# A change to a kernel

A Trainium2 kernel in raw Bass for eight cores. Each change is traced through the code before it is run; then its result is given, and at the end why.

## The inputs

From the reference program:

~~~python
D_MODEL = 2048
BATCH = 4
SEQ = 4096
DEPTH = 1
POOL_WIDTH = D_MODEL // 2
POOL_WINDOWS = (2, 4, 8, 16)
N_POOL_GROUPS = len(POOL_WINDOWS)
POOL_GROUP = POOL_WIDTH // N_POOL_GROUPS
CONV_WIDTH = D_MODEL // 2
CONV_KERNEL = 31
D_FF = ((8 * D_MODEL // 3 + 255) // 256) * 256
N_BRANCHES = 2
IN_WIDTH = POOL_WIDTH + 2 * CONV_WIDTH + N_BRANCHES * D_MODEL
FFN_RESIDUAL_WEIGHT = 0.5
EPS = 1e-6
kernel_name = "gated_pool_conformer_macaron_block"
def setup_inputs(seed: int = 0) -> dict:
    key = jax.random.key(seed)
    ks = jax.random.split(key, 24)
    f32 = jnp.float32
    def nrm(k, shape, fan_in, scale=1.0):
        return (jax.random.normal(k, shape, f32) * (scale * fan_in ** -0.5)).astype(f32)
    def gain(k, shape):
        return (1.0 + 0.02 * jax.random.normal(k, shape, f32)).astype(f32)
    L = DEPTH
    return {
        "x": jax.random.normal(ks[0], (BATCH, SEQ, D_MODEL), f32),
        "ffn1_norm": gain(ks[1], (L, D_MODEL)),
        "ffn1_w_in": nrm(ks[2], (L, D_MODEL, 2 * D_FF), D_MODEL),
        "ffn1_w_out": nrm(ks[3], (L, D_FF, D_MODEL), D_FF),
        "mix_norm": gain(ks[4], (L, D_MODEL)),
        "w_in": nrm(ks[5], (L, D_MODEL, IN_WIDTH), D_MODEL),
        "b_in": (0.02 * jax.random.normal(ks[6], (L, IN_WIDTH), f32)).astype(f32),
        "pool_w_grp": nrm(ks[7], (L, N_POOL_GROUPS, POOL_GROUP, POOL_GROUP), POOL_GROUP),
        "pool_scale": gain(ks[8], (L, POOL_WIDTH)),
        "pool_w_proj": nrm(ks[9], (L, POOL_WIDTH, D_MODEL), POOL_WIDTH),
        "conv_dw": nrm(ks[10], (L, CONV_KERNEL, CONV_WIDTH), CONV_KERNEL),
        "conv_b": (0.02 * jax.random.normal(ks[11], (L, CONV_WIDTH), f32)).astype(f32),
        "conv_ln_g": gain(ks[12], (L, CONV_WIDTH)),
        "conv_ln_b": (0.02 * jax.random.normal(ks[13], (L, CONV_WIDTH), f32)).astype(f32),
        "conv_w_proj": nrm(ks[14], (L, CONV_WIDTH, D_MODEL), CONV_WIDTH),
        "w_out": nrm(ks[15], (L, D_MODEL, D_MODEL), D_MODEL),
        "ffn2_norm": gain(ks[16], (L, D_MODEL)),
        "ffn2_w_in": nrm(ks[17], (L, D_MODEL, 2 * D_FF), D_MODEL),
        "ffn2_w_out": nrm(ks[18], (L, D_FF, D_MODEL), D_FF),
        "final_norm": gain(ks[19], (D_MODEL,)),
    }
~~~

## The kernel

This version passes the check below. Parts that the changes do not touch are left out, as marked.

~~~python
from contextlib import ExitStack
import numpy as np
import concourse.bass as bass
import concourse.mybir as mybir
from concourse.bass_utils import run_bass_kernel_spmd
F32 = mybir.dt.float32
BF16 = mybir.dt.bfloat16
AF = mybir.ActivationFunctionType
ALU = mybir.AluOpType
D = 2048
DFF = 5632
NKD = D // 128
NKF = DFF // 128
SEQ = 4096
BATCH = 4
TOK_CORE = 2048
T = 1024
HALO = 32
WCOL = T + HALO
NT = TOK_CORE // T
POOLW = 1024
CONVW = 1024
KCONV = 31
INW = POOLW + 2 * CONVW + 2 * D
EPS = 1e-6
RING = 4
NBANK = 8
PE, ACT, DVE, POOL, SP = "tensor", "scalar", "vector", "gpsimd", "sync"
ENGS = (PE, ACT, DVE, POOL, SP)
# ... lines 30 to 32 left out
C_NF = C_N3 + NKD
C_BIN = C_NF + NKD
C_PSC = C_BIN + INW // 128
C_CVB = C_PSC + 8
C_LNG = C_CVB + 8
C_LNB = C_LNG + 8
C_CVK = C_LNB + 8
C_MASK = C_CVK + 8 * KCONV
C_EPS = C_MASK + 1
C_INVC = C_EPS + 1
NCST = C_INVC + 4 * HALO
class Buf:
    __slots__ = ("name", "w", "r")
    def __init__(self, name):
        self.name = name
        self.w = None
        self.r = []
class Prog:
    def __init__(self, nc, stack, dry=False):
        self.nc = nc
        self.stack = stack
        self.dry = dry
        self.q = {e: [] for e in ENGS}
        self.sems = {}
        self.cnt = {}
        self.seen = {e: {} for e in ENGS}
        for e in ENGS:
            self.newsem(e)
        self.n_ops = 0
    def newsem(self, key):
        if not self.dry:
            self.sems[key] = self.stack.enter_context(self.nc.semaphore("s_" + str(key)))
        self.cnt[key] = 0
        return key
    def _deps(self, eng, reads, writes):
        need = {}
        def add(tok, raw):
            if tok is None:
                return
            key, val, teng = tok
            if teng == eng and key == eng and eng == PE:
                return
            if need.get(key, 0) < val:
                need[key] = val
# ... lines 77 to 83 left out
        for key, val in need.items():
# ... lines 85 to 87 left out
        return out
    def op(self, eng, fn, reads=(), writes=(), semkey=None, incval=1):
        if self.dry:
            return None
        waits = self._deps(eng, reads, writes)
        key = semkey if semkey is not None else eng
        self.cnt[key] += incval
        tok = (key, self.cnt[key], eng)
        sems = self.sems
        sem = sems[key]
        def emit(e, waits=waits, fn=fn, sem=sem, incval=incval):
            for k, v in waits:
                e.wait_ge(sems[k], v)
            fn(e).then_inc(sem, incval)
        self.q[eng].append(emit)
        self.n_ops += 1
        for b in writes:
            b.w = tok
            b.r = []
        for b in reads:
            b.r.append(tok)
        return tok
    def wait_for(self, eng, bufs):
        if self.dry:
            return
        waits = self._deps(eng, bufs, ())
        sems = self.sems
        def emit(e, waits=waits):
            for k, v in waits:
                e.wait_ge(sems[k], v)
        self.q[eng].append(emit)
    def emit_all(self):
        with self.nc.Block() as block:
            for ename in ENGS:
                lst = self.q[ename]
                if not lst:
                    continue
                def body(e, lst=lst):
                    for f in lst:
                        f(e)
                getattr(block, ename)(body)
THIRDS = [(0, 352), (352, 704), (704, 1056)]
HALVES = [(32, 544), (544, 1056)]
PG = 528
NPG = NKF
class WStream:
    def __init__(self, P, ring):
        self.P = P
        self.ring = ring
        self.n = 0
        self.bufs = [Buf(f"ring{i}") for i in range(RING)]
        self.semk = [P.newsem(f"ring{i}") for i in range(RING)]
        self.early = []
    def get(self, wt, k0, nk, c0, gate=()):
        if self.early:
            return self.early.pop(0)
        s = self.n % RING
        self.n += 1
        src = wt[k0 * 128:(k0 + nk) * 128, c0:c0 + 256].rearrange("(kc p) c -> p kc c", p=128)
        dst = self.ring[s]
        self.P.op(POOL, lambda e, dst=dst, src=src, nk=nk: e.dma_start(out=dst[:, 0:nk, :], in_=src),
                  reads=list(gate), writes=[self.bufs[s]], semkey=self.semk[s], incval=16)
        return s
def emit_program(nc, st, dr):
    P = Prog(nc, st)
    def sb(name, shape, dt):
        return st.enter_context(nc.sbuf_tensor(name, shape, dt))
    H = sb("H", [128, NKD, WCOL], BF16)
    BIG = sb("BIG", [128, NPG * PG], F32)
    SG = sb("SG", [128, 8 * PG], F32)
    CST = sb("CST", [128, NCST], F32)
    ONES = sb("ONES", [128, 128], F32)
    NTMP = 4
    TMP = [sb(f"TMP{i}", [128, WCOL], F32) for i in range(NTMP)]
    RS = sb("RS", [128, WCOL], F32)
    ACC = sb("ACC", [128, WCOL], F32)
    ACC2 = sb("ACC2", [128, WCOL], F32)
    GH = sb("GH", [128, 8, HALO], F32)
    UH = sb("UH", [128, 8, 16], F32)
    ring = [sb(f"ring{i}", [128, 16, 256], BF16) for i in range(RING)]
    banks = [st.enter_context(nc.psum_tensor(f"bank{i}", [128, 512], F32)) for i in range(NBANK)]
    W = WStream(P, ring)
    ACTB = BIG[:].bitcast(BF16).rearrange("p (c w) -> p c w", w=WCOL)
    GC = BIG[:, 0:20 * PG].rearrange("p (c w) -> p c w", w=WCOL)
    SGBF = SG[:].bitcast(BF16).rearrange("p (c w) -> p c w", w=WCOL)
    XS = SG[:].rearrange("p (c w) -> p c w", w=WCOL)
    XHV = H[:].rearrange("p c w -> p (c w)").bitcast(F32).rearrange("p (c w) -> p c w", w=WCOL)
    BIGX = BIG[:].rearrange("p (c w) -> p c w", w=WCOL)
# ... lines 176 to 179 left out
    b_CST, b_ONES = Buf("CST"), Buf("ONES")
    SEGB = [0, 352, 368, 512, 544, 704, 880, 1024, 1056]
    b_RSs = [Buf(f"RS{q}") for q in range(len(SEGB) - 1)]
    b_ACCs = [Buf(f"ACCs{q}") for q in range(len(SEGB) - 1)]
    b_ACC2, b_GH, b_UH = Buf("ACC2"), Buf("GH"), Buf("UH")
    b_ACC = b_ACCs
    b_bank = [Buf(f"bank{i}") for i in range(NBANK)]
    def seg(bufs, lo, hi):
        return [b for q, b in enumerate(bufs) if SEGB[q] < hi and SEGB[q + 1] > lo]
    def rsb(lo, hi):
        return seg(b_RSs, lo, hi)
    def gcb(s):
        return [pg[2 * s], pg[2 * s + 1]]
    def xsb(s):
        return [sgp[2 * s], sgp[2 * s + 1]]
    def merged(j):
        return ACTB[:, 20 + j, :]
    def pld(j):
        return ACTB[:, 36 + j, :]
    def sgb(j):
        return SGBF[:, j, :] if j < 8 else ACTB[:, 28 + j, :]
    def sgb_b(j):
        return [sgp[j]] if j < 8 else [pg[28 + j]]
    def uslot(s):
        return BIG[:, (20 + 4 * s) * PG:(24 + 4 * s) * PG].rearrange("p (c w) -> p c w", w=WCOL)
    def uslot_b(s):
        return pg[20 + 4 * s:24 + 4 * s]
    def ptile(s):
        return BIG[:, (28 + 4 * s) * PG:(32 + 4 * s) * PG].rearrange("p (c w) -> p c w", w=WCOL)
    def ptile_b(s):
        return pg[28 + 4 * s:32 + 4 * s]
    CNPG = [12, 13, 14, 15, 16, 17, 18, 19]
    CSLOT = [8, 9, 0, 1, 2, 3, 4, 5]
    state = {"bank": 0, "tmp": 0, "pe": 0.0, "tm": (0.0, 0.0)}
    held = set()
    def nbank():
        i = state["bank"]
        while i in held:
            i = (i + 1) % NBANK
        state["bank"] = (i + 1) % NBANK
        return i
    def ntmp():
        i = state["tmp"]
        state["tmp"] = (i + 1) % NTMP
        return i
    def cst(c):
        return CST[:, c:c + 1]
    def tl(pieces, i):
        if len(pieces) == 3:
            return pieces[i]
        return (i * 528, i * 528 + 512)
    def tlb(t, pieces, i):
        if len(pieces) == 3:
            return b_T[t][2 * i:2 * i + 2]
        return b_T[t][3 * i:3 * i + 3]
    P.op(SP, lambda e: e.dma_start(out=CST[:], in_=dr["cst"]), writes=[b_CST], semkey=P.newsem("cload"), incval=16)
    P.op(DVE, lambda e: e.memset(ONES[:], 1.0), writes=[b_ONES])
    xT, outT = dr["xT"], dr["outT"]
    dx = {k: [Buf(f"{k}_{j}") for j in range(NKD)] for k in ("x2", "x3", "x4")}
    b_out = [Buf(f"out{j}") for j in range(NKD)]
    sem_slot = {}
    def slot_sem(kind, s):
        if (kind, s) not in sem_slot:
            sem_slot[(kind, s)] = P.newsem(f"{kind}{s}")
        return sem_slot[(kind, s)]
    def load(dst, dst_b, src, src_b, key):
        P.op(SP, lambda e: e.dma_start(out=dst, in_=src), reads=src_b, writes=dst_b, semkey=key, incval=16)
    def rows(t, j):
        return t[j * 128:(j + 1) * 128, :]
    def mm_group(dsts, s, kb, nk, nkc, m, rhs, pieces):
        def mm(e):
            ins = None
            for kc in range(nk):
                k = kb + kc
                for (lo, hi), d in zip(pieces, dsts):
                    ins = e.matmul(banks[d][:, 0:hi - lo], ring[s][:, kc, m * 128:(m + 1) * 128], rhs(k)[:, lo:hi],
                                   start=(k == 0), stop=(k == nkc - 1))
            return ins
        return mm
    def proj(wt, nkc, c0, rhs, rb, pieces, stream=False, order=None, mid=None):
        dst = [[nbank() for _ in pieces] for m in range(2)]
        step = sum(max(hi - lo, 60) / 2400.0 + 0.0022 for lo, hi in pieces)
        for kb in range(0, nkc, 16):
            nk = min(16, nkc - kb)
            s = W.get(wt, kb, nk, c0)
            if stream:
                ks = order if order is not None else list(range(nk))
                for q, kc in enumerate(ks):
                    def mm(e, s=s, kc=kc, q=q):
                        ins = None
                        for m in range(2):
                            for (lo, hi), d in zip(pieces, dst[m]):
                                ins = e.matmul(banks[d][:, 0:hi - lo], ring[s][:, kc, m * 128:(m + 1) * 128],
                                               rhs(kc)[:, lo:hi], start=(q == 0), stop=(q == nkc - 1))
                        return ins
                    P.op(PE, mm, reads=[W.bufs[s]] + rb(kc), writes=[b_bank[d] for m in range(2) for d in dst[m]])
                    if mid is not None and q in mid:
                        mid[q](dst)
                state["pe"] += 2 * nk * step
                state["tm"] = (state["pe"], state["pe"])
            else:
                deps = [b for k in range(kb, kb + nk) for b in rb(k)]
                tm = []
                for m in range(2):
                    P.op(PE, mm_group(dst[m], s, kb, nk, nkc, m, rhs, pieces), reads=[W.bufs[s]] + deps,
                         writes=[b_bank[d] for d in dst[m]])
                    state["pe"] += nk * step
                    tm.append(state["pe"])
                state["tm"] = tuple(tm)
        return dst
    def rhs_H(k):
        return H[:, k, :]
    def hb(k):
        return [b_H[k]]
    class Finish:
        def __init__(self, acc, b_acc, n, dst, b_dst, lo0):
            self.acc, self.b_acc, self.n, self.dst, self.b_dst, self.lo0 = acc, b_acc, n, dst, b_dst, lo0
            self.at = []
        def mm(self, lo, hi, bnk, off):
            P.op(PE, lambda e: e.matmul(banks[bnk][:, off:off + hi - lo], ONES[:], self.acc[:, lo:hi],
                                        start=True, stop=True),
                 reads=self.b_acc + [b_ONES], writes=[b_bank[bnk]])
            self.at.append((lo, hi, bnk, off))
        def main(self):
            if self.lo0 == 0:
                pcs = [(0, 512), (512, 1024)]
            else:
                pcs = HALVES
            for lo, hi in pcs:
                self.mm(lo, hi, nbank(), 0)
        def rest(self, bnk):
            if self.lo0 == 0:
                self.mm(1024, 1056, bnk, 352)
        def root(self, p0, p1):
            cuts = [0, 352, 512, 704, 1024, 1056] if self.lo0 == 0 else [32, 288, 544, 800, 1056]
            for lo, hi in zip(cuts, cuts[1:]) if p0 == self.lo0 else ():
                a, z, bnk, off = next(q for q in self.at if q[0] <= lo and hi <= q[1])
                b_d = seg(self.b_dst, lo, hi)
                P.op(ACT, lambda e, lo=lo, hi=hi, bnk=bnk, o=off + lo - a: e.activation(
                    out=self.dst[:, lo:hi], in_=banks[bnk][:, o:o + hi - lo], func=AF.Sqrt, bias=cst(C_EPS),
                    scale=1.0 / self.n), reads=[b_bank[bnk], b_CST], writes=b_d + ([b_bank[bnk]] if off else []))
            for lo, hi in zip(cuts, cuts[1:]):
                if lo < p0 or hi > p1:
                    continue
                b_d = seg(self.b_dst, lo, hi)
                P.op(DVE, lambda e, lo=lo, hi=hi: e.reciprocal(out=self.dst[:, lo:hi], in_=self.dst[:, lo:hi]),
                     reads=b_d, writes=b_d)
    def stats_rs(acc, b_acc, lo):
        f = Finish(acc, b_acc, D, RS, b_RSs, lo)
        return {11: lambda dst: f.main(), 15: lambda dst: f.rest(dst[0][0])}, f.root
    class Stats:
        def __init__(self, acc, b_acc, lo, cg):
            self.acc, self.b_acc, self.lo, self.cg = acc, b_acc, lo, cg
            self.k = 0
            self.first = None
            self.pend = []
        def flush(self):
# ... lines 337 to 350 left out
            self.pend = []
        def feed(self, j, x, xb, h_dve=False):
            lo = self.lo
            n = WCOL - lo
            t = ntmp()
            P.op(ACT, lambda e: e.activation(out=TMP[t][:, 0:n], in_=x[:, lo:WCOL], func=AF.Square),
                 reads=xb, writes=b_T[t])
            if self.cg is not None:
                cg = self.cg + j
                if h_dve:
                    P.op(DVE, lambda e: e.tensor_scalar(out=H[:, j, lo:WCOL], in0=x[:, lo:WCOL], scalar1=cst(cg),
                                                        scalar2=None, op0=ALU.mult),
                         reads=xb + [b_CST], writes=[b_H[j]])
                else:
                    P.op(ACT, lambda e: e.activation(out=H[:, j, lo:WCOL], in_=x[:, lo:WCOL], func=AF.Copy,
                                                     scale=cst(cg)), reads=xb + [b_CST], writes=[b_H[j]])
            self.pend.append(t)
    def ffn_in(w_in, pieces, stats0, hooks):
        for b in range(NKF // 2):
            dg = proj(w_in, NKD, b * 256, rhs_H, hb, pieces, stream=(b == 0), mid=stats0[0] if b == 0 else None)
            ts = [ntmp(), ntmp()]
            if b == 0:
                work = [(m, i) for i in range(len(pieces)) for m in range(2)]
            else:
                work = [(m, i) for m in range(2) for i in range(len(pieces))]
            for m, i in work:
                lo, hi = pieces[i]
                if b == 0 and m == 0:
                    stats0[1](lo, hi)
                a, z = tl(pieces, i)
                t = ts[m]
                tb = tlb(t, pieces, i)
                P.op(DVE, lambda e, t=t, a=a, z=z, lo=lo, hi=hi, d=dg[m][i]: e.tensor_tensor(
                    out=TMP[t][:, a:z], in0=banks[d][:, 0:hi - lo], in1=RS[:, lo:hi], op=ALU.mult),
                    reads=[b_bank[dg[m][i]]] + rsb(lo, hi), writes=tb)
                P.op(ACT, lambda e, t=t, a=a, z=z: e.activation(out=TMP[t][:, a:z], in_=TMP[t][:, a:z], func=AF.Silu),
                     reads=tb, writes=tb)
            du = proj(w_in, NKD, DFF + b * 256, rhs_H, hb, pieces)
            for m in range(2):
                for i in range(len(pieces)):
                    lo, hi = pieces[i]
                    a, z = tl(pieces, i)
                    t = ts[m]
                    tb = tlb(t, pieces, i)
                    P.op(DVE, lambda e, t=t, a=a, z=z, lo=lo, hi=hi, d=du[m][i]: e.tensor_tensor(
                        out=TMP[t][:, a:z], in0=banks[d][:, 0:hi - lo], in1=TMP[t][:, a:z], op=ALU.mult),
                        reads=[b_bank[du[m][i]]] + tb, writes=tb)
                for i in range(len(pieces)):
                    lo, hi = pieces[i]
                    a, z = tl(pieces, i)
                    t = ts[m]
                    tb = tlb(t, pieces, i)
                    j = 2 * b + m
                    P.op(DVE, lambda e, t=t, a=a, z=z, lo=lo, hi=hi, j=j: e.tensor_tensor(
                        out=ACTB[:, j, lo:hi], in0=TMP[t][:, a:z], in1=RS[:, lo:hi], op=ALU.mult),
                        reads=tb + rsb(lo, hi), writes=[pg[j]])
            if b in hooks:
                hooks[b]()
    def out_stage(wt, nkc, rhs, rb, pieces, scale, home, x_load, x_store, stats, side=None, ahead=4, stream=False):
        lo = pieces[0][0]
        for cb in range(NKD // 2):
            dy = proj(wt, nkc, cb * 256, rhs, rb, pieces, stream=stream and cb == 0)
            stats.flush()
            for m in range(2):
                j = 2 * cb + m
                x, xb, _ = home(j)
                for i, (a, z) in enumerate(pieces):
                    P.op(DVE, lambda e, x=x, a=a, z=z, d=dy[m][i]: e.scalar_tensor_tensor(
                        out=x[:, a:z], in0=banks[d][:, 0:z - a], scalar=scale, in1=x[:, a:z],
                        op0=ALU.mult, op1=ALU.add), reads=[b_bank[dy[m][i]]] + xb, writes=xb)
                stats.feed(j, x, xb)
            for m in range(2):
                x_store(2 * cb + m)
            for m in range(2):
                if 2 * cb + m + ahead < NKD:
                    x_load(2 * cb + m + ahead)
            if side is not None:
                side(cb)
        stats.flush()
    def store_to(name, home, lo=HALO):
        def f(j):
            x, xb, key = home(j)
            P.op(SP, lambda e: e.dma_start(out=rows(dr[name], j)[:, lo:WCOL], in_=x[:, lo:WCOL]), reads=xb,
                 writes=[dx[name][j]], semkey=slot_sem("st_", key), incval=16)
        return f
    def load_from(name, home, lo=HALO):
        def f(j):
            x, xb, key = home(j)
            load(x[:, lo:WCOL], xb, rows(dr[name], j)[:, lo:WCOL], [dx[name][j]], slot_sem("ld_", key))
        return f
    def load_input(ti, home, late=()):
        def f(j):
            x, xb, key = home(j)
            if ti == 0:
                load(x[:, 0:WCOL], xb, xT[j * 128:(j + 1) * 128, 0:WCOL], list(late), slot_sem("ld_", key))
            else:
                c0 = HALO + ti * T
                load(x[:, HALO:WCOL], xb, xT[j * 128:(j + 1) * 128, c0:c0 + T], [], slot_sem("ld_", key))
        return f
    def home4(j):
        s = j % 4
        return XS[:, s, :], xsb(s), f"xs{s}"
    def home2(base):
        def f(j):
            s = base + j % 2
            return XS[:, s, :], xsb(s), f"xs{s}"
        return f
    def home_last(j):
        if 4 <= j < 12:
            c = j - 4
            return XHV[:, c, :], [b_H[2 * c], b_H[2 * c + 1]], f"xh{c}"
        if j < 4:
            x, xb = [(RS[:], b_RSs), (ACC2[:], [b_ACC2]), (TMP[2][:], b_T[2]), (TMP[3][:], b_T[3])][j]
            return x, xb, f"xl{j}"
        s = j % 4
        return XS[:, s, :], xsb(s), f"xs{s}"
    def home_big(j):
        return BIGX[:, j, :], [pg[2 * j], pg[2 * j + 1]], f"xb{j}"
    def home_x2(j):
        if j >= 12:
            return home4(j)
        return BIGX[:, 10 + j, :], [pg[20 + 2 * j], pg[21 + 2 * j]], f"xb{10 + j}"
    def mixer(ti, pieces, stats0):
        first = ti == 0
        lo0 = pieces[0][0]
        cv = {"n": 0, "ready": 0, "t": 0.0}
        state["pe"] = 0.0
        def conv_op():
            q = cv["n"]
            cv["n"] += 1
            pr, r = divmod(q, 2 * KCONV)
            i, jj = divmod(r, 2)
            j = 2 * pr + jj
            g, c = GC[:, j, :], GC[:, CSLOT[j], :]
            gb, cb_ = gcb(j), gcb(CSLOT[j])
            if i == 0:
                P.op(DVE, lambda e: e.tensor_scalar(
                    out=c[:, HALO:WCOL], in0=g[:, 2:2 + T], scalar1=cst(C_CVK + j * KCONV), scalar2=cst(C_CVB + j),
                    op0=ALU.mult, op1=ALU.add), reads=gb + [b_CST], writes=cb_)
            else:
                P.op(DVE, lambda e: e.scalar_tensor_tensor(
                    out=c[:, HALO:WCOL], in0=g[:, 2 + i:2 + i + T], scalar=cst(C_CVK + j * KCONV + i),
                    in1=c[:, HALO:WCOL], op0=ALU.mult, op1=ALU.add), reads=gb + cb_ + [b_CST], writes=cb_)
        def until(t):
            while cv["n"] < 2 * KCONV * cv["ready"] and cv["t"] + 1.3 <= t + 0.6:
                conv_op()
                cv["t"] += 1.3
            cv["t"] = max(cv["t"], t)
        def dve(cost, t):
            until(t)
            cv["t"] += cost
        def sig(b_out, out, d, n, cbias):
            P.op(ACT, lambda e: e.activation(out=out, in_=banks[d][:, 0:n], func=AF.Sigmoid, bias=cst(cbias)),
                 reads=[b_bank[d], b_CST], writes=b_out)
# ... lines 505 to 507 left out
        ORD = [12, 13, 14, 15] + list(range(12))
        for b in range(4):
# ... lines 510 to 512 left out
            if b == 0:
                cv["t"] = state["pe"] + 2.0
                work = [(m, i) for i in range(len(pieces)) for m in range(2)]
            else:
                work = [(m, i) for m in range(2) for i in range(len(pieces))]
            for m, i in work:
                j = 2 * b + m
                lo, hi = pieces[i]
                if b == 0 and m == 0:
                    stats0[1](lo, hi)
                if b < 2:
                    dve(0.66, tm[m])
                    P.op(DVE, lambda e, j=j, lo=lo, hi=hi, d=da[m][i]: e.tensor_tensor(
                        out=GC[:, j, lo:hi], in0=banks[d][:, 0:hi - lo], in1=RS[:, lo:hi], op=ALU.mult),
                        reads=[b_bank[da[m][i]]] + rsb(lo, hi), writes=gcb(j))
                else:
                    P.op(ACT, lambda e, j=j, lo=lo, hi=hi, d=da[m][i]: e.activation(
                        out=GC[:, j, lo:hi], in_=banks[d][:, 0:hi - lo], func=AF.Identity, bias=cst(C_BIN + 8 + j)),
                        reads=[b_bank[da[m][i]], b_CST], writes=gcb(j))
            dg = proj(dr["w_in"], NKD, POOLW + CONVW + b * 256, rhs_H, hb, pieces, stream=(b == 1),
                      order=ORD if b == 1 else None)
            tm = state["tm"]
            def normalise(ks):
                for k in ks:
                    x, xb, _ = home_x2(k)
                    dve(1.28, tm[0] - 13.0)
                    P.op(DVE, lambda e, x=x, k=k: e.scalar_tensor_tensor(
                        out=H[:, k, lo0:WCOL], in0=x[:, lo0:WCOL], scalar=cst(C_N2 + k), in1=RS[:, lo0:WCOL],
                        op0=ALU.mult, op1=ALU.mult), reads=xb + rsb(lo0, WCOL) + [b_CST], writes=[b_H[k]])
# ... lines 542 to 583 left out
        def pool_windows(gi, t0):
# ... lines 585 to 601 left out
            PL = ACTB[:, 36 + j0:38 + j0, :]
# ... lines 603 to 618 left out
        def pool_mix(gi):
            j0 = 2 * gi
            wt = dr["pool_w_grp"]
            dm = proj(wt[gi * 256:(gi + 1) * 256, :], 2, 0, lambda k: pld(j0 + k), lambda k: [pg[36 + j0 + k]], HALVES)
            for m in range(2):
                for i, (lo, hi) in enumerate(HALVES):
                    P.op(ACT, lambda e, m=m, lo=lo, hi=hi, d=dm[m][i]: e.activation(
                        out=pld(j0 + m)[:, lo:hi], in_=banks[d][:, 0:hi - lo], func=AF.Copy, scale=cst(C_PSC + j0 + m)),
                        reads=[b_bank[dm[m][i]], b_CST], writes=[pg[36 + j0 + m]])
# ... lines 628 to 650 left out
        def gate_a(cb):
            dga = proj(dr["w_in"], NKD, POOLW + 2 * CONVW + cb * 256, rhs_H, hb, HALVES)
            ts = [ntmp(), ntmp()]
            for m in range(2):
                j = 2 * cb + m
                for i, (lo, hi) in enumerate(HALVES):
                    a, z = tl(HALVES, i)
                    sig(tlb(ts[m], HALVES, i), TMP[ts[m]][:, a:z], dga[m][i], hi - lo, C_BIN + 24 + j)
            return ts
        ts_next = gate_a(0)
        pool_mix(3)
        for cb in range(8):
# ... lines 663 to 675 left out
        bk = None
        def cc(j):
            return GC[:, CSLOT[j], :]
        def ccb(j):
            return gcb(CSLOT[j])
        def mean_mm(js):
            for i, (lo, hi) in enumerate(HALVES):
                for j in js:
                    src, srcb = (ACC, b_ACCs) if j < 0 else (cc(j), ccb(j))
                    P.op(PE, lambda e, j=j, lo=lo, hi=hi, d=bk[i], src=src: e.matmul(
                        banks[d][:], ONES[:], src[:, lo:hi], start=(j < 0), stop=(j == 7)),
                         reads=srcb + [b_ONES], writes=[b_bank[bk[i]]])
        def presum(j):
            a, ab = (cc(0), ccb(0)) if j == 1 else (ACC, b_ACCs)
            P.op(POOL, lambda e: e.tensor_tensor(out=ACC[:, HALO:WCOL], in0=a[:, HALO:WCOL], in1=cc(j)[:, HALO:WCOL],
                                                 op=ALU.add), reads=ab + ccb(j), writes=b_ACCs)
        def gate_b(cb, m, dgb):
            j = 2 * cb + m
            for i, (lo, hi) in enumerate(HALVES):
                sig(sgb_b(j), sgb(j)[:, lo:hi], dgb[m][i], hi - lo, C_BIN + 40 + j)
        for cb in range(7):
            dgb = proj(dr["w_in"], NKD, POOLW + 2 * CONVW + D + cb * 256, rhs_H, hb, HALVES)
            for m in range(2):
                gate_b(cb, m, dgb)
            if cb == 4:
                until(1e9)
            if cb == 5:
                for j in range(1, 6):
                    presum(j)
        assert cv["n"] == 8 * KCONV
        bk = [nbank(), nbank()]
        held.update(bk)
        mean_mm((-1, 6, 7))
        sq = [nbank(), nbank()]
        held.update(sq)
        b_ch = [[Buf(f"lnc{j}_{i}") for i in range(2)] for j in range(8)]
        s_gb = W.get(dr["w_in"], 0, NKD, POOLW + 2 * CONVW + D + 7 * 256)
        s_bb = [W.get(dr["conv_w_proj"], 0, 8, q * 256) for q in range(3)]
        dgb = [[nbank() for _ in HALVES] for m in range(2)]
        def gb7(m):
            P.op(PE, mm_group(dgb[m], s_gb, 0, NKD, NKD, m, rhs_H, HALVES),
                 reads=[W.bufs[s_gb]] + b_H, writes=[b_bank[d] for d in dgb[m]])
        def centre(i):
            lo, hi = HALVES[i]
            for j in range(8):
                P.op(DVE, lambda e, j=j: e.scalar_tensor_tensor(
                    out=cc(j)[:, lo:hi], in0=banks[bk[i]][:], scalar=-1.0 / CONVW, in1=cc(j)[:, lo:hi],
                    op0=ALU.mult, op1=ALU.add), reads=[b_bank[bk[i]]] + ccb(j), writes=[b_ch[j][i]])
        tsq = []
        def square(i, j):
            lo, hi = HALVES[i]
            if j % 2 == 0:
                tsq.append(ntmp())
            t = tsq[-1]
            a, z = tl(HALVES, j % 2)
            tb = tlb(t, HALVES, j % 2)
            P.op(ACT, lambda e: e.activation(out=TMP[t][:, a:z], in_=cc(j)[:, lo:hi], func=AF.Square),
                 reads=[b_ch[j][i]], writes=tb)
            return t, a, z, tb
        def pairs(at):
            for j in range(0, 8, 2):
                (t, a, z, tb), (t2, a2, z2, tb2) = at[j], at[j + 1]
                P.op(POOL, lambda e, t=t, a=a, z=z, t2=t2, a2=a2, z2=z2: e.tensor_tensor(
                    out=TMP[t][:, a:z], in0=TMP[t][:, a:z], in1=TMP[t2][:, a2:z2], op=ALU.add), reads=tb + tb2, writes=tb)
        def sumsq(i, at):
            for j in range(0, 8, 2):
                t, a, z, tb = at[j]
                P.op(PE, lambda e, t=t, a=a, z=z, j=j: e.matmul(banks[sq[i]][:], ONES[:], TMP[t][:, a:z],
                                                               start=(j == 0), stop=(j == 6)),
                     reads=tb + [b_ONES], writes=[b_bank[sq[i]]])
        def root_act(i):
            lo, hi = HALVES[i]
            for lo in (lo, lo + 256):
                P.op(ACT, lambda e, lo=lo, o=lo - HALVES[i][0]: e.activation(
                    out=ACC[:, lo:lo + 256], in_=banks[sq[i]][:, o:o + 256], func=AF.Sqrt, bias=cst(C_EPS),
                    scale=1.0 / CONVW), reads=[b_bank[sq[i]], b_CST], writes=seg(b_ACCs, lo, lo + 256))
        def scale(i):
            lo, hi = HALVES[i]
            for q in (lo, lo + 256):
                b_d = seg(b_ACCs, q, q + 256)
                P.op(DVE, lambda e, q=q: e.reciprocal(out=ACC[:, q:q + 256], in_=ACC[:, q:q + 256]), reads=b_d, writes=b_d)
            for j in range(8):
                P.op(DVE, lambda e, j=j: e.tensor_tensor(out=cc(j)[:, lo:hi], in0=cc(j)[:, lo:hi], in1=ACC[:, lo:hi],
                                                         op=ALU.mult),
                     reads=[b_ch[j][i]] + seg(b_ACCs, lo, hi), writes=[b_ch[j][i]])
        CNV = [ACTB[:, 12 + j, :] for j in range(4)]
        CNV += [ACC2[:].bitcast(BF16)[:, q * WCOL:(q + 1) * WCOL] for q in range(2)]
        CNV += [RS[:].bitcast(BF16)[:, q * WCOL:(q + 1) * WCOL] for q in range(2)]
        b_own = [[pg[12 + j]] for j in range(4)] + [[b_ACC2]] * 2 + [b_RSs] * 2
        b_cn = [[Buf(f"cn{j}_{i}") for i in range(2)] for j in range(8)]
        def silu(i):
            lo, hi = HALVES[i]
            for j in range(8):
                P.op(ACT, lambda e, j=j: e.activation(out=CNV[j][:, lo:hi], in_=cc(j)[:, lo:hi], func=AF.Silu,
                                                      bias=cst(C_LNB + j), scale=cst(C_LNG + j)),
                     reads=[b_ch[j][i], b_CST] + ccb(j), writes=[b_cn[j][i]] + (b_own[j] if i == 0 and j in (0, 1, 2, 3, 4, 6) else []))
# ... lines 772 to 775 left out
        centre(1)
        gate_b(7, 0, dgb)
        sumsq(0, at0)
        at1 = [square(1, j) for j in range(8)]
        pairs(at1)
        gb7(1)
        root_act(0)
        scale(0)
        silu(0)
        sumsq(1, at1)
        root_act(1)
        scale(1)
        silu(1)
        gate_b(7, 1, dgb)
        held.clear()
        def bb_mm(s, cb, i, m):
            lo, hi = HALVES[i]
            d = nbank()
            def mm(e):
                ins = None
                for k in range(8):
                    ins = e.matmul(banks[d][:], ring[s][:, k, m * 128:(m + 1) * 128], CNV[k][:, lo:hi],
                                   start=(k == 0), stop=(k == 7))
                return ins
            P.op(PE, mm, reads=[W.bufs[s]] + [b_cn[k][i] for k in range(8)] + cn_all, writes=[b_bank[d]])
            return d
        def bb_out(cb, i, m, d):
            lo, hi = HALVES[i]
            j = 2 * cb + m
            t = ntmp()
            a, z = tl(HALVES, i)
            tb = tlb(t, HALVES, i)
            P.op(DVE, lambda e: e.tensor_tensor(out=TMP[t][:, a:z], in0=banks[d][:], in1=sgb(j)[:, lo:hi], op=ALU.mult),
                 reads=[b_bank[d]] + sgb_b(j), writes=tb)
            P.op(DVE, lambda e: e.tensor_tensor(out=merged(j)[:, lo:hi], in0=TMP[t][:, a:z], in1=merged(j)[:, lo:hi],
                                                op=ALU.add), reads=tb + [pg[20 + j]], writes=[pg[20 + j]])
        cn_all = [b for q in (0, 1, 2, 3) for b in [pg[12 + q]]] + [b_ACC2] + b_RSs
        for c0 in (0, 4):
            ss = (s_bb if c0 == 0 else []) + [W.get(dr["conv_w_proj"], 0, 8, (c0 + q) * 256)
                                              for q in range(3 if c0 == 0 else 0, 4)]
            order = [(q, i, m) for i in range(2) for q in range(4) for m in range(2)] if c0 == 0 else \
                [(q, i, m) for q in range(4) for m in range(2) for i in range(2)]
            for q, i, m in order:
                bb_out(c0 + q, i, m, bb_mm(ss[q], c0 + q, i, m))
        ld = load_from("x2", home4)
        for j in range(4):
            ld(j)
        sx = Stats(ACC, b_ACC, HALO, C_N3)
        out_stage(dr["w_out"], NKD, merged, lambda k: [pg[20 + k]], HALVES, 1.0, home4, ld, store_to("x3", home4), sx,
                  stream=True)
    def acts(k):
        return ACTB[:, k, :]
    def acts_b(k):
        return [pg[k]]
    def last_out(wt, ti):
        PA, PB = (HALO, 704), (704, WCOL)
# ... lines 832 to 836 left out
        def otmp():
            t = cnt["t"]
            cnt["t"] = 1 - t
            return t
# ... lines 841 to 852 left out
        def evict(j, ps, lo, hi, d):
            x, xb, _ = home_last(j)
            P.op(DVE, lambda e: e.scalar_tensor_tensor(
                out=x[:, lo:hi], in0=banks[d][:, 0:hi - lo], scalar=0.5, in1=x[:, lo:hi], op0=ALU.mult, op1=ALU.add),
                reads=[b_bank[d]] + xb, writes=[b_x[j][p] for p in ps])
        def square(j, ps, lo, hi):
            x = home_last(j)[0]
            t = otmp()
            P.op(ACT, lambda e: e.activation(out=TMP[t][:, lo:hi], in_=x[:, lo:hi], func=AF.Square),
                 reads=[b_x[j][p] for p in ps], writes=b_T[t])
            pend.append((t, lo, hi, ps))
        for cb in range(6):
# ... lines 865 to 871 left out
        add_up()
        def products(slots, pieces, mid=None):
            dst = [[nbank() for _ in pieces] for m in range(2)]
            for q, (s, kb, nk) in enumerate(slots):
                deps = [b for k in range(kb, kb + nk) for b in acts_b(k)]
                for m in range(2):
                    P.op(PE, mm_group(dst[m], s, kb, nk, NKF, m, acts, pieces), reads=[W.bufs[s]] + deps,
                         writes=[b_bank[d] for d in dst[m]])
                if mid is not None and q == 0:
                    mid()
            return dst
        def fetch(cb):
            return [(W.get(wt, kb, min(16, NKF - kb), cb * 256), kb, min(16, NKF - kb)) for kb in range(0, NKF, 16)]
        def settle(cb, p, dst, pieces):
            for m in range(2):
                j = 2 * cb + m
                for i, (a, z) in enumerate(pieces):
                    evict(j, (p,), a, z, dst[m][i])
                square(j, (p,), *part[p])
                add_up()
        def sums(pieces):
            at = []
            for lo, hi in pieces:
                d = nbank()
                P.op(PE, lambda e, lo=lo, hi=hi, d=d: e.matmul(banks[d][:, 0:hi - lo], ONES[:], ACC[:, lo:hi],
                                                               start=True, stop=True),
                     reads=seg(b_ACCs, lo, hi) + [b_ONES], writes=[b_bank[d]])
                at.append(d)
            return at
        def finish(p, pieces, at):
            for (lo, hi), d in zip(pieces, at):
                P.op(ACT, lambda e, lo=lo, hi=hi, d=d: e.activation(
                    out=ACC[:, lo:hi], in_=banks[d][:, 0:hi - lo], func=AF.Sqrt, bias=cst(C_EPS), scale=1.0 / D),
                    reads=[b_bank[d], b_CST], writes=seg(b_ACCs, lo, hi))
            for lo, hi in pieces:
                P.op(DVE, lambda e, lo=lo, hi=hi: e.reciprocal(out=ACC[:, lo:hi], in_=ACC[:, lo:hi]),
                     reads=seg(b_ACCs, lo, hi), writes=seg(b_ACCs, lo, hi))
            lo, hi = part[p]
            for j in range(NKD):
                x = home_last(j)[0]
                P.op(DVE, lambda e, x=x, j=j: e.scalar_tensor_tensor(
                    out=x[:, lo:hi], in0=x[:, lo:hi], scalar=cst(C_NF + j), in1=ACC[:, lo:hi],
                    op0=ALU.mult, op1=ALU.mult), reads=[b_x[j][p]] + seg(b_ACCs, lo, hi) + [b_CST], writes=[b_x[j][p]])
                ob = Buf(f"outl{j}_{p}")
                b_last.append(ob)
                P.op(SP, lambda e, x=x, j=j: e.dma_start(
                    out=outT[j * 128:(j + 1) * 128, ti * T + lo - HALO:ti * T + hi - HALO], in_=x[:, lo:hi]),
                    reads=[b_x[j][p]], writes=[ob], semkey=P.newsem(f"sl{j}_{p}"), incval=16)
# ... lines 920 to 930 left out
        s6 = fetch(6)
        d6b = products(s6, [PB])
        settle(6, 1, d6b, [PB])
        pb = [(704, 880), (880, WCOL)]
        finish(1, pb, sums(pb))
        P.wait_for(SP, b_last + b_out)
    early = [W.get(dr["ffn1_w_in"], 0, NKD, 0)]
    for j in range(NKD):
        load_input(0, home_big, [] if j < 2 else [W.bufs[0]])(j)
    early += [W.get(dr["ffn1_w_in"], 0, NKD, c0, home_big(NKD - 1)[1]) for c0 in (DFF, 256, DFF + 256)]
    W.early = early
    s0 = Stats(ACC2, [b_ACC2], 0, C_N1)
    for j in range(NKD):
        s0.feed(j, *home_big(j)[:2], h_dve=(j % 2 == 0))
        if j % 2 == 1:
            s0.flush()
    s0.flush()
    fin = None
    for ti in range(NT):
        last = ti == NT - 1
        pieces = THIRDS if ti == 0 else HALVES
        lo = pieces[0][0]
        hooks = {}
        if fin is not None:
            hooks[0] = fin[0]
            for q in range(NKD):
                hooks[1 + q] = (lambda q=q, fin=fin: fin[1](q))
        li = load_input(ti, home4, [pg[NKF - 12]])
        def pre(li=li):
            for j in range(4):
                li(j)
        hooks[NKF // 2 - 2] = pre
        ffn_in(dr["ffn1_w_in"], pieces, stats_rs(ACC2, [b_ACC2], lo), hooks)
        sx = Stats(ACC, b_ACC, lo, C_N2)
        out_stage(dr["ffn1_w_out"], NKF, acts, acts_b, pieces, 0.5, home4, li, store_to("x2", home4, lo), sx)
        mixer(ti, pieces, stats_rs(ACC, b_ACC, lo))
        hooks = {}
        st_in = stats_rs(ACC, b_ACC, HALO)
        if not last:
            hx = home2(0)
# ... lines 971 to 973 left out
            def pre(l3=l3, ln=ln):
                for j in range(2):
                    l3(j)
                for j in range(2):
                    ln(j)
# ... lines 979 to 982 left out
            def side(cb, sn=sn, ln=ln, hn=hn):
                sn.flush()
                for m in range(2):
                    sn.feed(2 * cb + m, *hn(2 * cb + m)[:2])
                for m in range(2):
                    if 2 * cb + m + 2 < NKD:
                        ln(2 * cb + m + 2)
                if cb == 7:
                    sn.flush()
            out_stage(dr["ffn2_w_out"], NKF, acts, acts_b, HALVES, 0.5, hx, l3, store_to("x4", hx), sf, side=side, ahead=2)
            l4 = load_from("x4", home4)
            def fin_a(l4=l4):
                f = Finish(ACC, b_ACC, D, ACC, b_ACC, HALO)
                f.main()
                f.root(HALO, WCOL)
                for j in range(4):
                    l4(j)
            def fin_b(j, ti=ti, l4=l4):
                x, xb, key = home4(j)
                P.op(DVE, lambda e: e.scalar_tensor_tensor(
                    out=x[:, HALO:WCOL], in0=x[:, HALO:WCOL], scalar=cst(C_NF + j), in1=ACC[:, HALO:WCOL],
                    op0=ALU.mult, op1=ALU.mult), reads=xb + b_ACC + [b_CST], writes=xb)
                P.op(SP, lambda e: e.dma_start(out=outT[j * 128:(j + 1) * 128, ti * T:(ti + 1) * T], in_=x[:, HALO:WCOL]),
                     reads=xb, writes=[b_out[j]], semkey=slot_sem("so_", key), incval=16)
                if j + 4 < NKD:
                    l4(j + 4)
# ... lines 1009 to 1011 left out
            def pre(l3=l3):
                for j in range(12, NKD):
                    l3(j)
# ... lines 1015 to 1021 left out
def build_nc():
    nc = bass.Bass("TRN2", target_bir_lowering=False)
    ntok = NT * T
    dr = {}
    def din(name, shape):
        dr[name] = nc.dram_tensor(name, list(shape), F32, kind="ExternalInput").ap()
# ... lines 1028 to 1038 left out
    dr["outT"] = nc.dram_tensor("outT", [D, ntok], F32, kind="ExternalOutput").ap()
    for k in ("x2", "x3", "x4"):
        dr[k] = nc.dram_tensor(k, [D, WCOL], F32, kind="Internal").ap()
# ... lines 1042 to 1046 left out
    def put(col, vec):
        n = vec.shape[0] // 128
        c[:, col:col + n] = vec.reshape(n, 128).T
# ... lines 1050 to 1084 left out
    cst = {True: pack_consts(small, True), False: pack_consts(small, False)}
# ... lines 1086 to 1098 left out
_NC_CACHE = {}
# ... lines 1100 to 1111 left out
~~~

## The check

Each version is built for the chip and then run in the instruction-level simulator with its race detector on. The run must end, and the outputs must be finite and agree with the reference within bounds. A version can fail by a data race, a semaphore race, a deadlock, NaN or inf, wrong values, a read of memory that it has not written, or a refusal by the build. The simulator fills memory that was never written with NaN and refuses most reads of bytes that still belong to an earlier tile.

## Change 1, to the kernel above

~~~diff
--- before.py
+++ after.py
@@ -242,8 +242,8 @@
         if (kind, s) not in sem_slot:
             sem_slot[(kind, s)] = P.newsem(f"{kind}{s}")
         return sem_slot[(kind, s)]
-    def load(dst, dst_b, src, src_b, key):
-        P.op(SP, lambda e: e.dma_start(out=dst, in_=src), reads=src_b, writes=dst_b, semkey=key, incval=16)
+    def load(dst, dst_b, src, src_b, key, eng=SP):
+        P.op(eng, lambda e: e.dma_start(out=dst, in_=src), reads=src_b, writes=dst_b, semkey=key, incval=16)
     def rows(t, j):
         return t[j * 128:(j + 1) * 128, :]
     def mm_group(dsts, s, kb, nk, nkc, m, rhs, pieces):
@@ -295,6 +295,7 @@
         def __init__(self, acc, b_acc, n, dst, b_dst, lo0):
             self.acc, self.b_acc, self.n, self.dst, self.b_dst, self.lo0 = acc, b_acc, n, dst, b_dst, lo0
             self.at = []
+            self.cuts = [0, 352, 512, 704, 1024, 1056] if lo0 == 0 else [32, 288, 544, 800, 1056]
         def mm(self, lo, hi, bnk, off):
             P.op(PE, lambda e: e.matmul(banks[bnk][:, off:off + hi - lo], ONES[:], self.acc[:, lo:hi],
                                         start=True, stop=True),
@@ -307,26 +308,23 @@
                 pcs = HALVES
             for lo, hi in pcs:
                 self.mm(lo, hi, nbank(), 0)
-        def rest(self, bnk):
+        def rest(self):
             if self.lo0 == 0:
-                self.mm(1024, 1056, bnk, 352)
-        def root(self, p0, p1):
-            cuts = [0, 352, 512, 704, 1024, 1056] if self.lo0 == 0 else [32, 288, 544, 800, 1056]
-            for lo, hi in zip(cuts, cuts[1:]) if p0 == self.lo0 else ():
+                self.mm(1024, 1056, self.at[0][2], 0)
+        def roots(self, tail):
+            for lo, hi in zip(self.cuts, self.cuts[1:]):
+                if (lo >= 1024) != tail:
+                    continue
                 a, z, bnk, off = next(q for q in self.at if q[0] <= lo and hi <= q[1])
                 b_d = seg(self.b_dst, lo, hi)
                 P.op(ACT, lambda e, lo=lo, hi=hi, bnk=bnk, o=off + lo - a: e.activation(
                     out=self.dst[:, lo:hi], in_=banks[bnk][:, o:o + hi - lo], func=AF.Sqrt, bias=cst(C_EPS),
-                    scale=1.0 / self.n), reads=[b_bank[bnk], b_CST], writes=b_d + ([b_bank[bnk]] if off else []))
-            for lo, hi in zip(cuts, cuts[1:]):
-                if lo < p0 or hi > p1:
-                    continue
-                b_d = seg(self.b_dst, lo, hi)
+                    scale=1.0 / self.n), reads=[b_bank[bnk], b_CST], writes=b_d)
                 P.op(DVE, lambda e, lo=lo, hi=hi: e.reciprocal(out=self.dst[:, lo:hi], in_=self.dst[:, lo:hi]),
                      reads=b_d, writes=b_d)
-    def stats_rs(acc, b_acc, lo):
+    def stats_rs(acc, b_acc, lo, q=6):
         f = Finish(acc, b_acc, D, RS, b_RSs, lo)
-        return {11: lambda dst: f.main(), 15: lambda dst: f.rest(dst[0][0])}, f.root
+        return {q: lambda dst: (f.main(), f.roots(False)), q + 3: lambda dst: (f.rest(), f.roots(True))}, None
     class Stats:
         def __init__(self, acc, b_acc, lo, cg):
             self.acc, self.b_acc, self.lo, self.cg = acc, b_acc, lo, cg
@@ -375,8 +373,6 @@
                 work = [(m, i) for m in range(2) for i in range(len(pieces))]
             for m, i in work:
                 lo, hi = pieces[i]
-                if b == 0 and m == 0:
-                    stats0[1](lo, hi)
                 a, z = tl(pieces, i)
                 t = ts[m]
                 tb = tlb(t, pieces, i)
@@ -438,11 +434,11 @@
             x, xb, key = home(j)
             load(x[:, lo:WCOL], xb, rows(dr[name], j)[:, lo:WCOL], [dx[name][j]], slot_sem("ld_", key))
         return f
-    def load_input(ti, home, late=()):
+    def load_input(ti, home, late=(), eng=SP):
         def f(j):
             x, xb, key = home(j)
             if ti == 0:
-                load(x[:, 0:WCOL], xb, xT[j * 128:(j + 1) * 128, 0:WCOL], list(late), slot_sem("ld_", key))
+                load(x[:, 0:WCOL], xb, xT[j * 128:(j + 1) * 128, 0:WCOL], list(late), slot_sem("lp_" if eng == POOL else "ld_", key), eng)
             else:
                 c0 = HALO + ti * T
                 load(x[:, HALO:WCOL], xb, xT[j * 128:(j + 1) * 128, c0:c0 + T], [], slot_sem("ld_", key))
@@ -475,8 +471,18 @@
         lo0 = pieces[0][0]
         cv = {"n": 0, "ready": 0, "t": 0.0}
         state["pe"] = 0.0
+        def chunk_sum(j):
+            a, ab = (GC[:, CSLOT[0], :], gcb(CSLOT[0])) if j == 1 else (ACC, b_ACCs)
+            P.op(DVE, lambda e: e.tensor_tensor(out=ACC[:, HALO:WCOL], in0=a[:, HALO:WCOL],
+                                                in1=GC[:, CSLOT[j], HALO:WCOL], op=ALU.add),
+                 reads=ab + gcb(CSLOT[j]), writes=b_ACCs)
+            cv["t"] += 1.25
         def conv_op():
             q = cv["n"]
+            if q % (2 * KCONV) == 4 and q > 4:
+                for j in range(q // KCONV - 2, q // KCONV):
+                    if j > 0:
+                        chunk_sum(j)
             cv["n"] += 1
             pr, r = divmod(q, 2 * KCONV)
             i, jj = divmod(r, 2)
@@ -484,9 +490,9 @@
             g, c = GC[:, j, :], GC[:, CSLOT[j], :]
             gb, cb_ = gcb(j), gcb(CSLOT[j])
             if i == 0:
-                P.op(DVE, lambda e: e.tensor_scalar(
-                    out=c[:, HALO:WCOL], in0=g[:, 2:2 + T], scalar1=cst(C_CVK + j * KCONV), scalar2=cst(C_CVB + j),
-                    op0=ALU.mult, op1=ALU.add), reads=gb + [b_CST], writes=cb_)
+                P.op(ACT, lambda e: e.activation(
+                    out=c[:, HALO:WCOL], in_=g[:, 2:2 + T], func=AF.Identity, scale=cst(C_CVK + j * KCONV),
+                    bias=cst(C_CVB + j)), reads=gb + [b_CST], writes=cb_)
             else:
                 P.op(DVE, lambda e: e.scalar_tensor_tensor(
                     out=c[:, HALO:WCOL], in0=g[:, 2 + i:2 + i + T], scalar=cst(C_CVK + j * KCONV + i),
@@ -518,8 +524,6 @@
             for m, i in work:
                 j = 2 * b + m
                 lo, hi = pieces[i]
-                if b == 0 and m == 0:
-                    stats0[1](lo, hi)
                 if b < 2:
                     dve(0.66, tm[m])
                     P.op(DVE, lambda e, j=j, lo=lo, hi=hi, d=da[m][i]: e.tensor_tensor(
@@ -685,10 +689,6 @@
                     P.op(PE, lambda e, j=j, lo=lo, hi=hi, d=bk[i], src=src: e.matmul(
                         banks[d][:], ONES[:], src[:, lo:hi], start=(j < 0), stop=(j == 7)),
                          reads=srcb + [b_ONES], writes=[b_bank[bk[i]]])
-        def presum(j):
-            a, ab = (cc(0), ccb(0)) if j == 1 else (ACC, b_ACCs)
-            P.op(POOL, lambda e: e.tensor_tensor(out=ACC[:, HALO:WCOL], in0=a[:, HALO:WCOL], in1=cc(j)[:, HALO:WCOL],
-                                                 op=ALU.add), reads=ab + ccb(j), writes=b_ACCs)
         def gate_b(cb, m, dgb):
             j = 2 * cb + m
             for i, (lo, hi) in enumerate(HALVES):
@@ -697,15 +697,13 @@
             dgb = proj(dr["w_in"], NKD, POOLW + 2 * CONVW + D + cb * 256, rhs_H, hb, HALVES)
             for m in range(2):
                 gate_b(cb, m, dgb)
-            if cb == 4:
+            if cb == 5:
                 until(1e9)
-            if cb == 5:
-                for j in range(1, 6):
-                    presum(j)
+                bk = [nbank(), nbank()]
+                held.update(bk)
+                mean_mm((-1,))
         assert cv["n"] == 8 * KCONV
-        bk = [nbank(), nbank()]
-        held.update(bk)
-        mean_mm((-1, 6, 7))
+        mean_mm((6, 7))
         sq = [nbank(), nbank()]
         held.update(sq)
         b_ch = [[Buf(f"lnc{j}_{i}") for i in range(2)] for j in range(8)]
@@ -781,12 +779,12 @@
         gb7(1)
         root_act(0)
         scale(0)
+        gate_b(7, 1, dgb)
+        sumsq(1, at1)
         silu(0)
-        sumsq(1, at1)
         root_act(1)
         scale(1)
         silu(1)
-        gate_b(7, 1, dgb)
         held.clear()
         def bb_mm(s, cb, i, m):
             lo, hi = HALVES[i]
@@ -815,8 +813,23 @@
                                               for q in range(3 if c0 == 0 else 0, 4)]
             order = [(q, i, m) for i in range(2) for q in range(4) for m in range(2)] if c0 == 0 else \
                 [(q, i, m) for q in range(4) for m in range(2) for i in range(2)]
+            for g in ((0, 1), (2, 3)) if c0 == 0 else ():
+                lo, hi = HALVES[0]
+                qm = [(q, m) for q in g for m in range(2)]
+                ds = [nbank() for _ in qm]
+                for k in range(8):
+                    def mm(e, k=k):
+                        ins = None
+                        for (q, m), d in zip(qm, ds):
+                            ins = e.matmul(banks[d][:], ring[ss[q]][:, k, m * 128:(m + 1) * 128], CNV[k][:, lo:hi],
+                                           start=(k == 0), stop=(k == 7))
+                        return ins
+                    P.op(PE, mm, reads=[W.bufs[ss[q]] for q in g] + [b_cn[k][0]] + b_own[k], writes=[b_bank[d] for d in ds])
+                for (q, m), d in zip(qm, ds):
+                    bb_out(q, 0, m, d)
             for q, i, m in order:
-                bb_out(c0 + q, i, m, bb_mm(ss[q], c0 + q, i, m))
+                if c0 > 0 or i > 0:
+                    bb_out(c0 + q, i, m, bb_mm(ss[q], c0 + q, i, m))
         ld = load_from("x2", home4)
         for j in range(4):
             ld(j)
@@ -934,11 +947,10 @@
         pb = [(704, 880), (880, WCOL)]
         finish(1, pb, sums(pb))
         P.wait_for(SP, b_last + b_out)
-    early = [W.get(dr["ffn1_w_in"], 0, NKD, 0)]
+    W.early = [W.get(dr["ffn1_w_in"], 0, NKD, 0)]
+    ld0 = load_input(0, home_big, eng=POOL)
     for j in range(NKD):
-        load_input(0, home_big, [] if j < 2 else [W.bufs[0]])(j)
-    early += [W.get(dr["ffn1_w_in"], 0, NKD, c0, home_big(NKD - 1)[1]) for c0 in (DFF, 256, DFF + 256)]
-    W.early = early
+        ld0(j)
     s0 = Stats(ACC2, [b_ACC2], 0, C_N1)
     for j in range(NKD):
         s0.feed(j, *home_big(j)[:2], h_dve=(j % 2 == 0))
@@ -960,7 +972,7 @@
             for j in range(4):
                 li(j)
         hooks[NKF // 2 - 2] = pre
-        ffn_in(dr["ffn1_w_in"], pieces, stats_rs(ACC2, [b_ACC2], lo), hooks)
+        ffn_in(dr["ffn1_w_in"], pieces, stats_rs(ACC2, [b_ACC2], lo, 11 if ti == 0 else 6), hooks)
         sx = Stats(ACC, b_ACC, lo, C_N2)
         out_stage(dr["ffn1_w_out"], NKF, acts, acts_b, pieces, 0.5, home4, li, store_to("x2", home4, lo), sx)
         mixer(ti, pieces, stats_rs(ACC, b_ACC, lo))
@@ -994,7 +1006,7 @@
             def fin_a(l4=l4):
                 f = Finish(ACC, b_ACC, D, ACC, b_ACC, HALO)
                 f.main()
-                f.root(HALO, WCOL)
+                f.roots(False)
                 for j in range(4):
                     l4(j)
             def fin_b(j, ti=ti, l4=l4):
~~~

### Trace

1. The hunks, in diff order.
   - `load` and `load_input` gain `eng`. The first x load moves to the POOL queue with semaphores `lp_xb0`..`lp_xb15`.
   - `Finish`: `cuts` becomes an attribute, `rest` writes bank `self.at[0][2]` at offset 0, and `roots(tail)` replaces `root`.
   - `stats_rs` schedules both parts at stream trips q and q+3. Both `stats0[1]` calls go.
   - `conv_op`: tap 0 moves to ACT, and `chunk_sum` on DVE builds ACC in place of POOL `presum`.
   - `bk` banks are taken and `mean_mm((-1,))` is issued at cb 5; `mean_mm((6, 7))` follows the loop.
   - `gate_b(7, 1)` and `sumsq(1)` move ahead of `silu(0)`.
   - For c0 == 0, half 0 of the conv projection is streamed by k in two groups of four banks.
   - Early weight fetches drop from four to one, without gates. `fin_a` calls `roots(False)`.

2. POOL loads. Is the semaphore shared between issuing engines? `"lp_" if eng == POOL else "ld_"` keeps the names apart. Each is incremented by 16 for one DMA into `pg[2j], pg[2j+1]`. GpSimd may issue plain DMAs. Printed names give six more semaphores (16 new, against ld_xb0..9 dropped), roughly a hundred in all against the 256 on the core, of which some are reserved.

3. Early fetch. `W.early` holds slot 0 and n is 1. The first `get` pops 0 and the next takes slot 1. The removed gate `home_big(NKD - 1)[1]` only delayed slots 1 to 3, which had no earlier content.

4. `rest`. With lo0 = 0, THIRDS takes six banks and `main` the other two, at[0] = (0, 512, X, 0). `roots(False)` reads X for (0,352) and (352,512). `rest` then writes X columns 0..31 through `writes=[b_bank[bnk]]`, so PE waits for those ACT reads. `roots(True)` finds (1024, 1056, X, 0), o = 0. X is in no open accumulation group, so `start=True` clears nothing live. For lo0 = 32 no cut has lo >= 1024, so the tail call is empty.

5. RS written earlier. Every cut is written by `roots` at trips 6 and 9 (11 and 14 in the first `ffn_in`), before the work loop emits its readers. Each `activation` and `reciprocal` lists `seg(self.b_dst, lo, hi)`, so earlier readers of RS are waited for. `fin_a` uses lo0 = 32, where `roots(False)` covers all four cuts.

6. `chunk_sum`. q = 66 gives range(0, 2), so j = 1; q = 128 gives 2, 3; q = 190 gives 4, 5. Pairs end at q = 62, 124, 186, so each summed chunk is finished. Slots 8, 9, 0, 1, 2, 3 are not rewritten before then. ACC is ordered by `b_ACCs`. Whether the omitted part of `pool_windows` uses ACC as scratch is not visible; no verdict rests on it.

7. Tap 0 on ACT. Chunk 2 writes slot 0, which chunk 0's taps read; `writes=cb_` makes ACT wait for the DVE readers, and later taps list `cb_` as read. An ACTIVATE takes per-partition scale and bias, so the operands are legal.

8. `bk` at cb 5. `until(1e9)` emits all 248 taps first, so the sums are in the queue. `held.update(bk)` keeps cb 6's projection off both banks, so the `start=True` from ACC survives until (6, 7) add with start False. With bk = b, b+1, cb 6 takes b+2..b+5, sq takes b+6, b+7, and dgb takes b+2..b+5 again. The count fits eight banks.

9. Moved `gate_b(7, 1)` and `sumsq(1)`. dgb[1] is written by `gb7(1)` before it. `sumsq(1)` reads `tb` from `pairs(at1)`, already emitted. Both remain tracked.

10. Streamed projection. `P.op` stores `fn`, and `emit` calls `fn(e)` only from `emit_all`, after the whole program has been recorded. The new function is `def mm(e, k=k):`, with body `for (q, m), d in zip(qm, ds)` and `ring[ss[q]]`. Only `k` is bound. Do `qm`, `ds`, `ss`, `lo`, `hi` still hold the group's values at that time? They are locals of `mixer`, rebound by `for g in ((0, 1), (2, 3))` and by the c0 loop. The proj stream version, by contrast, binds `s=s, kc=kc, q=q`.

11. Values at emission. `lo, hi` is last set by `HALVES[0]`, so it stays (32, 544). `ss` is the c0 = 4 list. With s_gb in slot x, the c0 = 0 list is x+1, x+2, x+3, x, and the c0 = 4 gets produce the same slot numbers modulo 4, so `ss` is harmless. `qm` is [(2,0), (2,1), (3,0), (3,1)] for all sixteen operations. `ds` is the second group's banks for all of them: after `held.clear()` the pointer is b+6, so group one got b+6, b+7, b, b+1 and group two b+2..b+5.

12. What group one does on the machine. Its waits were computed at record time from `W.bufs[ss[q]] for q in g` with g = (0, 1): slots x+1 and x+2, plus `b_cn[k][0]`, `b_own[k]` and banks b+6, b+7, b, b+1. Its matmuls instead read ring slots x+3 and x and write b+2..b+5.

13. Is slot x ready by some other route? It is refilled by the last `W.get` of c0 = 0 (`range(3 ...)`), a POOL DMA that waits for `gb7(1)`, the last reader of s_gb. The first PE operation naming that new load is group two, issued after group one. Group one's other waits are on ACT `silu` counts, and nothing in that chain waits for ring semaphore x's new value. The Trainium skill's DMA page states that data has landed only once the full 16 increment has arrived, and that the ordering available is that semaphore. So the DMA write of slot x and the PE reads by group one are unordered: a data race on SBUF. Slot x+3 (`s_bb[2]`) is likewise read without its wait.

14. Banks b+2..b+5 were last read by `gate_b(7, 0)` and `gate_b(7, 1)` on ACT, issued before `silu(0)`; the b_cn waits cover those, so no race arises there.

15. Values as well. Group one never writes b+6, b+7, b, b+1, yet `bb_out(q, 0, m, d)` reads them for q = 0, 1. They hold old sums of squares and old sums of the conv chunks: finite, but wrong for output chunks 0 to 3 in half 0. Group two restarts the right banks with start at k = 0.

16. `order` with `i > 0` covers half 1 for c0 = 0 and everything for c0 = 4 through `bb_mm`, whose variables belong to its own call. That part holds.

17. Weighing. The late-bound `qm` and `ds` produce an unordered read of a ring slot under DMA refill, present on every schedule because no wait exists, and then wrong merged values for four chunks. The race occurs at group one's matmuls, before the wrong banks are consumed, and the race detector is on. The forecast is a data race, with wrong values as the alternative.

Verdict before the run: it fails with a data race (chance of passing: 4 in 100).

### Result

The version failed with a data race.

~~~text
RaceCondition: Single-core race (core 0)
READ(ring2) without proper synchronization with prior op WRITE(ring2) that updates s_ring2 to 448, but this READ only waited on s_ring2 >= 432. The prior op is SDMA packets on SWDGE queue 0 (qPoolDynamic) engines 0,1,2,3,4,5,6,7,8,9,10,11,12,13,14,15 (#126 on engine 0).
Prior Instruction I-34131 :  PL DMACopy out=[dt.bfloat16@ring2_set:[[4096, 128], [256, 8], [1, 256]]] in=[dt.float32@conv_w_proj_set+512:[[2048, 128], [262144, 8], [1, 256]]] queue=qPoolDynamic mode=Copy oob_is_err=True cce_op=AluOpType.bypass single_packet=False ant_dge_precooked=False  update:S[s_ring2]+=16
Current Instruction I-9209 :  PE Matmult out=[dt.float32@bank6_set:[[512, 128], [1, 512]]] in=[dt.bfloat16@BIG_set+12704:[[46464, 128], [1, 512]], dt.bfloat16@ring2_set:[[4096, 128], [1, 128]]] start_tensor_calc=True stop_tensor_calc=False tile_size=(128, 128) tile_position=(0, 0) 
~~~

## Trying a fix

Steps 10 to 13 found this fault. The PE matmult on bank6 with ring2 is group one's k = 0 product using the second group's qm and ds. It reads conv_w_proj columns from 512, the q = 2 slot, with a wait of 432 instead of 448. Binding the group's values at definition supplies the match.

~~~diff
--- before.py
+++ after.py
@@ -819,5 +819,5 @@
                 ds = [nbank() for _ in qm]
                 for k in range(8):
-                    def mm(e, k=k):
+                    def mm(e, k=k, qm=qm, ds=ds, ss=ss, lo=lo, hi=hi):
                         ins = None
                         for (q, m), d in zip(qm, ds):
~~~

Each stored function now reads the ring slots and writes the banks that its own reads and writes lists name, so the waits cover the matmuls and bb_out finds its products. No bank, semaphore or byte is added. The remaining risk is a fault that the early stop hid, likeliest from ACC now filling during the taps, should a left-out part of pool_windows use it as scratch. The other printed closures bind or own their values. Chance of passing: 86 in 100.

The patched version passed the check.

The run confirms that the binding closes the race and that the ACC risk named in the forecast did not show; the patched version was not run on a chip. It cures the fault, adds no wait and gives up no part of the change. The bindings of `ss`, `lo` and `hi` were not needed. "The other printed closures bind or own their values" is too broad: `centre` looks up `bk` late, harmlessly, because `bk` is final by then.

## Why change 1 failed

The deciding rule comes from the code: waits follow the buffers listed when `P.op` is called, while the accesses follow what the closure finds when `emit_all` runs it. Before the change, these products went only through `bb_mm`, whose arguments and locals belong to one call. A chip would be harmed. The Trainium skill's DMA page says data has landed only at the full 16.

The trace in hindsight. The forecast was right, and steps 10 to 13 decided it. Step 13 is loose where it puts group one's other waits on ACT `silu` counts: banks b and b+1, which step 12 lists, were last read by DVE in `centre`, so a DVE dependency is among them. It does not order the ring either. Step 13 argues slot x at length; the message names the other slot, which the step covers with "likewise read without its wait". Step 2's semaphore total rested on left-out lines; the version was built and ran, which settles that the semaphores suffice. Step 5's mixer timing and step 6's open question about ACC also rest on left-out lines; the pass of the patched version speaks for both. Step 15's second fault, wrong banks for chunks 0 to 3, follows from the code (no run showed it); the patched version binds `ds` and does not have it.

To carry over. When a loop adds closures that are recorded now and called after the loop, check that every name the body uses, and not only the innermost index, is bound at definition or stands for the same thing when the body is called; then compare the slots and banks the body will touch with those in the recorded reads and writes.
